# Down-projection of the squared-ReLU MLP on TensorE: a dedicated routine that works on two output tiles per weight block

A Trainium2 kernel in raw Bass, reviewed for correctness before it was run.

## The reference

~~~python
import math
import jax, jax.numpy as jnp
from jax import lax
import numpy as np
D_MODEL = 1024
BATCH = 1
SEQ = 1024
DEPTH = 2
N_MIXERS = 2
EPS = 1e-6
ATTN_HEADS = 16
ATTN_KV_HEADS = 4
ATTN_HEAD_DIM = D_MODEL // ATTN_HEADS
ATTN_GROUP = ATTN_HEADS // ATTN_KV_HEADS
WINDOW = 128
BLOCK = 128
ROPE_THETA = 500000.0
ROPE_DIM = ATTN_HEAD_DIM // 4
Q_W = ATTN_HEADS * ATTN_HEAD_DIM
KV_W = ATTN_KV_HEADS * ATTN_HEAD_DIM
MEM_LEN = 256
MEM_HEADS = 4
MEM_HEAD_DIM = 128
MEM_W = MEM_HEADS * MEM_HEAD_DIM
LRU_WIDTH = D_MODEL
LRU_BLOCKS = 8
LRU_BLOCK_DIM = LRU_WIDTH // LRU_BLOCKS
LRU_C = 8.0
CONV_WIDTH = 4
CONV_LEFT = (CONV_WIDTH - 1) // 2
ATTN_IN_W = Q_W + 2 * KV_W + MEM_W
LRU_IN_W = 2 * LRU_WIDTH + MEM_W
MIX_OUT_W = Q_W + MEM_W
D_FF = 4 * D_MODEL
NEG = -1e30
def rms_norm(x, g):
    xf = x.astype(jnp.float32)
    y = xf * lax.rsqrt(jnp.mean(xf * xf, axis=-1, keepdims=True) + EPS) * g.astype(jnp.float32)
    return y.astype(x.dtype)
def partial_rotary(t, positions):
    half = ROPE_DIM // 2
    inv_freq = ROPE_THETA ** (-2.0 * jnp.arange(half, dtype=jnp.float32) / ROPE_DIM)
    ang = positions.astype(jnp.float32)[..., None] * inv_freq
    cos = jnp.cos(ang)[:, :, None, :]
    sin = jnp.sin(ang)[:, :, None, :]
    tr = t[..., :ROPE_DIM].astype(jnp.float32)
    t1, t2 = tr[..., :half], tr[..., half:]
    rot = jnp.concatenate([t1 * cos - t2 * sin, t2 * cos + t1 * sin], axis=-1)
    return jnp.concatenate([rot.astype(t.dtype), t[..., ROPE_DIM:]], axis=-1)
def window_gqa(q, k, v, sinks):
    B, S = q.shape[0], q.shape[1]
    nb = S // BLOCK
    qb = q.reshape(B, nb, BLOCK, ATTN_KV_HEADS, ATTN_GROUP, ATTN_HEAD_DIM)
    pad = ((0, 0), (BLOCK, BLOCK), (0, 0), (0, 0))
    def bands(t):
        tb = jnp.pad(t, pad).reshape(B, nb + 2, BLOCK, ATTN_KV_HEADS, ATTN_HEAD_DIM)
        return jnp.concatenate([tb[:, :nb], tb[:, 1:nb + 1], tb[:, 2:]], axis=2)
    kb, vb = bands(k), bands(v)
    scores = jnp.einsum('bnqhgd,bnkhd->bnhgqk', qb, kb,
                        preferred_element_type=jnp.float32) * (ATTN_HEAD_DIM ** -0.5)
    q_idx = jnp.arange(BLOCK)
    k_idx = jnp.arange(3 * BLOCK)
    rel = k_idx[None, :] - BLOCK - q_idx[:, None]
    k_abs = jnp.arange(nb)[:, None] * BLOCK - BLOCK + k_idx[None, :]
    mask = (jnp.abs(rel) <= WINDOW)[None] & ((k_abs >= 0) & (k_abs < S))[:, None, :]
    scores = jnp.where(mask[None, :, None, None], scores, NEG)
    s = sinks.astype(jnp.float32).reshape(ATTN_KV_HEADS, ATTN_GROUP)[None, None, :, :, None, None]
    m = jnp.maximum(jnp.max(scores, axis=-1, keepdims=True), s)
    p = jnp.exp(scores - m)
    probs = p / (jnp.sum(p, axis=-1, keepdims=True) + jnp.exp(s - m))
    out = jnp.einsum('bnhgqk,bnkhd->bnqhgd', probs.astype(v.dtype), vb)
    return out.reshape(B, S, Q_W)
def memory_attention(mq, mk, mv):
    B, S = mq.shape[0], mq.shape[1]
    sc = jnp.einsum('bshd,bmhd->bhsm', mq, mk,
                    preferred_element_type=jnp.float32) * (MEM_HEAD_DIM ** -0.5)
    p = jax.nn.softmax(sc, axis=-1)
    out = jnp.einsum('bhsm,bmhd->bshd', p.astype(mv.dtype), mv)
    return out.reshape(B, S, MEM_W)
def centred_depthwise_conv(x, w, b):
    S = x.shape[1]
    xp = jnp.pad(x, ((0, 0), (CONV_LEFT, CONV_WIDTH - 1 - CONV_LEFT), (0, 0)))
    y = b
    for tap in range(CONV_WIDTH):
        y = y + xp[:, tap:tap + S] * w[tap]
    return y
def block_diag_linear(x, w, b):
    B, S = x.shape[0], x.shape[1]
    xr = x.reshape(B, S, LRU_BLOCKS, LRU_BLOCK_DIM)
    return jnp.einsum('bsnd,nde->bsne', xr, w).reshape(B, S, LRU_WIDTH) + b
def _linear_combine(c1, c2):
    a1, b1 = c1
    a2, b2 = c2
    return a1 * a2, a2 * b1 + b2
def rg_lru(x, wa, ba, wx, bx, lam, reverse):
    xf = x.astype(jnp.float32)
    r = jax.nn.sigmoid(block_diag_linear(x, wa, ba).astype(jnp.float32))
    i = jax.nn.sigmoid(block_diag_linear(x, wx, bx).astype(jnp.float32))
    log_a = -LRU_C * r * jax.nn.softplus(-lam.astype(jnp.float32))
    a = jnp.exp(log_a)
    u = jnp.sqrt(-jnp.expm1(2.0 * log_a)) * (i * xf)
    _, h = lax.associative_scan(_linear_combine, (a, u), axis=1, reverse=reverse)
    return h.astype(x.dtype)
def attn_mixer(h, positions, w_in, sinks):
    B, S = h.shape[0], h.shape[1]
    p = h @ w_in
    q, k, v, mq = jnp.split(p, [Q_W, Q_W + KV_W, Q_W + 2 * KV_W], axis=-1)
    q = partial_rotary(q.reshape(B, S, ATTN_HEADS, ATTN_HEAD_DIM), positions)
    k = partial_rotary(k.reshape(B, S, ATTN_KV_HEADS, ATTN_HEAD_DIM), positions)
    v = v.reshape(B, S, ATTN_KV_HEADS, ATTN_HEAD_DIM)
    return window_gqa(q, k, v, sinks), mq.reshape(B, S, MEM_HEADS, MEM_HEAD_DIM)
def lru_mixer(h, w_in, conv_w, conv_b, wa, ba, wx, bx, lam):
    B, S = h.shape[0], h.shape[1]
    p = h @ w_in
    xb, gate, mq = jnp.split(p, [LRU_WIDTH, 2 * LRU_WIDTH], axis=-1)
    xc = centred_depthwise_conv(xb, conv_w, conv_b)
    y = (rg_lru(xc, wa[0], ba[0], wx[0], bx[0], lam[0], False)
         + rg_lru(xc, wa[1], ba[1], wx[1], bx[1], lam[1], True))
    y = y * jax.nn.gelu(gate)
    return y, mq.reshape(B, S, MEM_HEADS, MEM_HEAD_DIM)
def squared_relu_mlp(h, w_up, w_down):
    return jnp.square(jax.nn.relu(h @ w_up)) @ w_down
def first_inputs(seed: int = 0) -> dict:
    key = jax.random.key(seed)
    ks = jax.random.split(key, 24)
    n_attn = (DEPTH + N_MIXERS - 1) // N_MIXERS
    n_lru = DEPTH // N_MIXERS
    f32 = jnp.float32
    def nrm(k, shape, scale):
        return jax.random.normal(k, shape, f32) * scale
    u = jax.random.uniform(ks[20], (n_lru, 2, LRU_WIDTH), f32, minval=0.9, maxval=0.999)
    s = u ** (1.0 / LRU_C)
    lam = jnp.log(s) - jnp.log1p(-s)
    positions = (jnp.arange(SEQ, dtype=jnp.int32)[None, :]
                 + jax.random.randint(ks[21], (BATCH, 1), 0, 1024, dtype=jnp.int32))
    return {
        "x": nrm(ks[0], (BATCH, SEQ, D_MODEL), 1.0),
        "mem": nrm(ks[1], (BATCH, MEM_LEN, D_MODEL), 1.0),
        "positions": positions,
        "mix_norm": 1.0 + nrm(ks[2], (DEPTH, D_MODEL), 0.05),
        "mlp_norm": 1.0 + nrm(ks[3], (DEPTH, D_MODEL), 0.05),
        "mem_norm": 1.0 + nrm(ks[4], (D_MODEL,), 0.05),
        "final_norm": 1.0 + nrm(ks[5], (D_MODEL,), 0.05),
        "w_mem_kv": nrm(ks[6], (DEPTH, D_MODEL, 2 * MEM_W), D_MODEL ** -0.5),
        "w_out": nrm(ks[7], (DEPTH, MIX_OUT_W, D_MODEL), MIX_OUT_W ** -0.5),
        "w_up": nrm(ks[8], (DEPTH, D_MODEL, D_FF), D_MODEL ** -0.5),
        "w_down": nrm(ks[9], (DEPTH, D_FF, D_MODEL), D_FF ** -0.5),
        "attn_w_in": nrm(ks[10], (n_attn, D_MODEL, ATTN_IN_W), D_MODEL ** -0.5),
        "attn_sinks": nrm(ks[11], (n_attn, ATTN_HEADS), 0.5),
        "lru_w_in": nrm(ks[12], (n_lru, D_MODEL, LRU_IN_W), D_MODEL ** -0.5),
        "lru_conv_w": nrm(ks[13], (n_lru, CONV_WIDTH, LRU_WIDTH), CONV_WIDTH ** -0.5),
        "lru_conv_b": nrm(ks[14], (n_lru, LRU_WIDTH), 0.02),
        "lru_wa": nrm(ks[15], (n_lru, 2, LRU_BLOCKS, LRU_BLOCK_DIM, LRU_BLOCK_DIM), LRU_BLOCK_DIM ** -0.5),
        "lru_ba": nrm(ks[16], (n_lru, 2, LRU_WIDTH), 0.02),
        "lru_wx": nrm(ks[17], (n_lru, 2, LRU_BLOCKS, LRU_BLOCK_DIM, LRU_BLOCK_DIM), LRU_BLOCK_DIM ** -0.5),
        "lru_bx": nrm(ks[18], (n_lru, 2, LRU_WIDTH), 0.02),
        "lru_lambda": lam,
    }
def first_block(x, mem, positions, mix_norm, mlp_norm, mem_norm, final_norm, w_mem_kv, w_out,
              w_up, w_down, attn_w_in, attn_sinks, lru_w_in, lru_conv_w, lru_conv_b,
              lru_wa, lru_ba, lru_wx, lru_bx, lru_lambda):
    B = mem.shape[0]
    mem_n = rms_norm(mem, mem_norm)
    for l in range(DEPTH):
        kind = l % N_MIXERS
        j = l // N_MIXERS
        h = rms_norm(x, mix_norm[l])
        kv = mem_n @ w_mem_kv[l]
        mk = kv[..., :MEM_W].reshape(B, MEM_LEN, MEM_HEADS, MEM_HEAD_DIM)
        mv = kv[..., MEM_W:].reshape(B, MEM_LEN, MEM_HEADS, MEM_HEAD_DIM)
        if kind == 0:
            mixed, mq = attn_mixer(h, positions, attn_w_in[j], attn_sinks[j])
        else:
            mixed, mq = lru_mixer(h, lru_w_in[j], lru_conv_w[j], lru_conv_b[j], lru_wa[j],
                                  lru_ba[j], lru_wx[j], lru_bx[j], lru_lambda[j])
        mo = memory_attention(mq, mk, mv)
        x = x + jnp.concatenate([mixed, mo], axis=-1) @ w_out[l]
        x = x + squared_relu_mlp(rms_norm(x, mlp_norm[l]), w_up[l], w_down[l])
    return rms_norm(x, final_norm)
DEPTH_2 = 1
HEAD_DIM = 64
SB_HEADS = 8
SW_HEADS = 8
SW_KV_HEADS = 2
SB_WIDTH = SB_HEADS * HEAD_DIM
SW_WIDTH = SW_HEADS * HEAD_DIM
SW_KV_WIDTH = SW_KV_HEADS * HEAD_DIM
MIX_WIDTH = SB_WIDTH + SW_WIDTH
RMS_EPS = 1e-6
NEG_INF = -1e30
IN_SPLIT_SIZES = (SB_WIDTH, SB_WIDTH, SB_WIDTH, SB_WIDTH, SW_WIDTH, SW_KV_WIDTH, SW_KV_WIDTH, SW_WIDTH)
IN_WIDTH = 4 * SB_WIDTH + 2 * SW_WIDTH + 2 * SW_KV_WIDTH
def rmsnorm(x, g):
    xf = x.astype(jnp.float32)
    y = xf * lax.rsqrt(jnp.mean(xf * xf, axis=-1, keepdims=True) + RMS_EPS)
    return (y * g.astype(jnp.float32)).astype(x.dtype)
def alibi_slopes(n):
    return jnp.asarray([2.0 ** (-8.0 * (h + 1) / n) for h in range(n)], dtype=jnp.float32)
def stick_breaking_attention(q, k, v):
    S, Dh = q.shape[1], q.shape[3]
    scale = Dh ** -0.5
    outs = []
    for start in range(0, S, BLOCK):
        end = start + BLOCK
        qb = q[:, start:end]
        kb = k[:, :end]
        vb = v[:, :end]
        z = jnp.einsum('bqhd,bkhd->bhqk', qb, kb).astype(jnp.float32) * scale
        qpos = start + jnp.arange(BLOCK)[:, None]
        kpos = jnp.arange(end)[None, :]
        causal = kpos < qpos
        log_beta = jax.nn.log_sigmoid(z)
        log_1mb = jnp.where(causal, jax.nn.log_sigmoid(-z), 0.0)
        later = lax.cumsum(log_1mb, axis=3, reverse=True) - log_1mb
        w = jnp.where(causal, jnp.exp(log_beta + later), 0.0)
        outs.append(jnp.einsum('bhqk,bkhd->bqhd', w.astype(v.dtype), vb))
    return jnp.concatenate(outs, axis=1)
def sliding_window_sink_attention(q, k, v, sinks, slopes):
    B, S, H, Dh = q.shape
    Hkv = k.shape[2]
    G = H // Hkv
    nb = S // BLOCK
    qb = q.reshape(B, nb, BLOCK, Hkv, G, Dh)
    def band(t):
        tb = t.reshape(B, nb, BLOCK, Hkv, Dh)
        prev = jnp.pad(tb[:, :-1], ((0, 0), (1, 0), (0, 0), (0, 0), (0, 0)))
        return jnp.concatenate([prev, tb], axis=2)
    kb, vb = band(k), band(v)
    s = jnp.einsum('bnqhgd,bnshd->bhgnqs', qb, kb).astype(jnp.float32) * (Dh ** -0.5)
    r = jnp.arange(BLOCK)[:, None]
    j = jnp.arange(2 * BLOCK)[None, :]
    rel = (BLOCK + r - j)
    kpos = (jnp.arange(nb)[:, None, None] - 1) * BLOCK + j[None]
    valid = (rel >= 0)[None] & (rel < WINDOW)[None] & (kpos >= 0)
    m = slopes.reshape(Hkv, G)[:, :, None, None, None]
    logits = s - m * rel.astype(jnp.float32)
    logits = jnp.where(valid, logits, NEG_INF)
    sink = jnp.broadcast_to(sinks.astype(jnp.float32).reshape(1, Hkv, G, 1, 1, 1),
                            logits.shape[:-1] + (1,))
    p = jax.nn.softmax(jnp.concatenate([logits, sink], axis=-1), axis=-1)[..., :-1]
    o = jnp.einsum('bhgnqs,bnshd->bnqhgd', p.astype(v.dtype), vb)
    return o.reshape(B, S, H, Dh)
def second_inputs(seed: int = 0) -> dict:
    key = jax.random.key(seed)
    ks = jax.random.split(key, 11)
    D = D_MODEL
    x = jax.random.normal(ks[0], (BATCH, SEQ, D), jnp.float32)
    c = jax.random.normal(ks[1], (BATCH, D), jnp.float32)
    w_ada = jax.random.normal(ks[2], (DEPTH_2, D, 3 * D), jnp.float32) * (0.5 * D ** -0.5)
    b_ada = jax.random.normal(ks[3], (DEPTH_2, 3 * D), jnp.float32) * 0.01
    norm_g = 1.0 + 0.01 * jax.random.normal(ks[4], (DEPTH_2, D), jnp.float32)
    w_in = jax.random.normal(ks[5], (DEPTH_2, D, IN_WIDTH), jnp.float32) * (D ** -0.5)
    sinks = jax.random.normal(ks[6], (DEPTH_2, SW_HEADS), jnp.float32) * 0.5
    w_out = jax.random.normal(ks[7], (DEPTH_2, MIX_WIDTH, D), jnp.float32) * (MIX_WIDTH ** -0.5)
    final_g = 1.0 + 0.01 * jax.random.normal(ks[8], (D,), jnp.float32)
    return {"x": x, "c": c, "w_ada": w_ada, "b_ada": b_ada, "norm_g": norm_g,
            "w_in": w_in, "sinks": sinks, "w_out": w_out, "final_g": final_g}
def second_block(x, c, w_ada, b_ada, norm_g, w_in, sinks, w_out, final_g):
    B, S, _ = x.shape
    slopes = alibi_slopes(SW_HEADS)
    offsets = np.cumsum(IN_SPLIT_SIZES)[:-1].tolist()
    cond = jax.nn.silu(c)
    for l in range(DEPTH_2):
        mod = cond @ w_ada[l] + b_ada[l]
        shift, scale, gate = jnp.split(mod, 3, axis=-1)
        h = rmsnorm(x, norm_g[l]) * (1.0 + scale[:, None, :]) + shift[:, None, :]
        proj = h @ w_in[l]
        sb_q, sb_k, sb_v, sb_g, sw_q, sw_k, sw_v, sw_g = jnp.split(proj, offsets, axis=-1)
        y_sb = stick_breaking_attention(
            sb_q.reshape(B, S, SB_HEADS, HEAD_DIM),
            sb_k.reshape(B, S, SB_HEADS, HEAD_DIM),
            sb_v.reshape(B, S, SB_HEADS, HEAD_DIM)).reshape(B, S, SB_WIDTH)
        y_sb = y_sb * jax.nn.silu(sb_g)
        y_sw = sliding_window_sink_attention(
            sw_q.reshape(B, S, SW_HEADS, HEAD_DIM),
            sw_k.reshape(B, S, SW_KV_HEADS, HEAD_DIM),
            sw_v.reshape(B, S, SW_KV_HEADS, HEAD_DIM),
            sinks[l], slopes).reshape(B, S, SW_WIDTH)
        y_sw = y_sw * jax.nn.silu(sw_g)
        y = jnp.concatenate([y_sb, y_sw], axis=-1) @ w_out[l]
        x = x + gate[:, None, :] * y
    return rmsnorm(x, final_g)
def setup_inputs(seed=0):
    out = dict(first_inputs(seed))
    for name, value in second_inputs(seed + 1).items():
        if name != "x":
            out[name + "_2"] = value
    return out
def reference(
    x, mem, positions, mix_norm, mlp_norm, mem_norm, final_norm, w_mem_kv, w_out, w_up, w_down,
    attn_w_in, attn_sinks, lru_w_in, lru_conv_w, lru_conv_b, lru_wa, lru_ba, lru_wx, lru_bx,
    lru_lambda, c_2, w_ada_2, b_ada_2, norm_g_2, w_in_2, sinks_2, w_out_2, final_g_2,
):
    x = first_block(
        x, mem, positions, mix_norm, mlp_norm, mem_norm, final_norm, w_mem_kv, w_out, w_up,
        w_down, attn_w_in, attn_sinks, lru_w_in, lru_conv_w, lru_conv_b, lru_wa, lru_ba, lru_wx,
        lru_bx, lru_lambda,
    )
    return second_block(
        x, c_2, w_ada_2, b_ada_2, norm_g_2, w_in_2, sinks_2, w_out_2, final_g_2,
    )
_drawn_inputs = setup_inputs
def setup_inputs(seed=0):
    import zlib
    import numpy as np
    out = dict(_drawn_inputs(seed))
    spreads = {}
    factors = {'mem_norm': 8.0,
     'attn_sinks': 8.0,
     'lru_ba': 8.0,
     'lru_bx': 8.0,
     'b_ada_2': 8.0,
     'norm_g_2': 8.0,
     'sinks_2': 64.0,
     'final_g_2': 27.767}
    for name, (base, spread) in spreads.items():
        noise = np.random.default_rng([zlib.crc32(name.encode()), seed]).standard_normal(out[name].shape)
        drawn = base * np.exp(spread * noise) if base else spread * noise
        out[name] = __import__('jax').numpy.asarray(drawn.astype(out[name].dtype))
    for name, factor in factors.items():
        out[name] = (out[name] * factor).astype(out[name].dtype)
    return out
~~~

## The kernel before

This version passed the check below.

Parts that the change does not touch are left out, as marked.

~~~python
from contextlib import ExitStack
import numpy as np
import concourse.bass as bass
from concourse import mybir
F32 = mybir.dt.float32
F32R = mybir.dt.float32r
BF16 = mybir.dt.bfloat16
I32 = mybir.dt.int32
ALU = mybir.AluOpType
ACT = mybir.ActivationFunctionType
AX = mybir.AxisListType
KB = 1024
VEC = {}
def _vec_layout():
    at = 0
    for name, n in (("mix_norm0", 8), ("mix_norm1", 8), ("mlp_norm0", 8), ("mlp_norm1", 8), ("mem_norm", 8),
                    ("final_norm", 8), ("norm_g_2", 8), ("final_g_2", 8), ("conv_w", 32), ("conv_b", 8),
                    ("ba", 16), ("bx", 16), ("lam", 16), ("c", 8), ("b_ada", 24), ("sinks", 16), ("sinks2", 8), ("nsinks", 16), ("nsinks2", 8)):
        VEC[name] = at
        at += n
    return at
NVEC = _vec_layout()
EPS = 1e-6
class Tally:
    def __init__(self, nc, ctx):
        self.nc, self.ctx = nc, ctx
        self.sems, self.counts, self.value, self.banks = {}, {}, {}, {}
        self.counting = True
    def sem(self, name):
        if name not in self.sems:
            self.sems[name] = self.ctx.enter_context(self.nc.semaphore(name))
# ... lines 32 to 66 left out
NR, NS, LA = 3, 3, 2
LOW, HIGH = slice(0, 512), slice(512, 1024)
HALF = (LOW, HIGH)
# ... lines 70 to 108 left out
ORDER = _order()
OUT_ORDER = (0, 1, 6, 7, 2, 3, 4, 5)
def program(nc, D, out):
    ctx = ExitStack()
    with ctx:
        def sb(name, shape, dt=F32):
            return ctx.enter_context(nc.sbuf_tensor(name, shape, dt))
        T = Tally(nc, ctx)
        raw = sb("raw", [128, NR, 1024])
        wsp = sb("wsp", [128, NS, 2, 1024], F32R)
        H = sb("H", [128, 2, 8, 1024], F32R)
# ... lines 120 to 129 left out
        PS = ctx.enter_context(nc.psum_tensor("PS", [128, 8, 512], F32))
        names = [0]
        def place(off, shape, dt=F32):
            names[0] += 1
            with ExitStack() as st:
                if off:
                    st.enter_context(nc.sbuf_tensor(f"pad{names[0]}", [128, int(off) // 4], F32))
                return st.enter_context(nc.sbuf_tensor(f"p{names[0]}", shape, dt))
# ... lines 138 to 144 left out
        def fz(ap):
            return ap.bitcast(F32)
        def pair_of(p, N=1024):
            return PS[:, 2 * p:2 * p + 2, :].rearrange("p a b -> p (a b)")[:, 0:N]
        def got(key, N=1024):
            return pair_of(T.banks.get(key, 0), N)
        def load(S, e, b):
            if b >= len(ORDER):
# ... lines 153 to 158 left out
        def split_hi(A, e, upto):
            while A.split <= upto and A.split < len(ORDER):
                b, n = A.split, ORDER[A.split][2] * 128
                for s in A.need(("raw", b), ("spent", b - NS) if b >= NS else None):
                    e.wait_ge(*s)
                e.activation(wsp[:, b % NS, 0, 0:n], raw[:, b % NR, 0:n], ACT.Copy).then_inc(*A.did(("whi", b)))
# ... lines 165 to 177 left out
        def block_lo(V, e, count=1):
            for _ in range(count):
                split_lo(V, e, V.b + LA)
                V.b += 1
        def take_pair(P):
            p = P.pair
            P.pair = (p + 1) % 4
            return p
        def weights(b, j, wi):
            return wsp[:, b % NS, wi, j * 128:j * 128 + 128]
        def begin_block(P, e, name):
            b = P.b
            assert ORDER[b][0] == name, (ORDER[b], name)
# ... lines 191 to 193 left out
            return b
        def three(e, ps, b, j, hi, lo, N, first, end):
            for i, (wi, x) in enumerate(((0, hi), (0, lo), (1, hi))):
                for c in range(0, N, 512):
# ... lines 198 to 200 left out
            return ins
        def pe_project(P, e, name, count, K, rhs, key, held, N=1024, first=None, beside=None):
            per = 8 // K
            for n in range(count):
                p = take_pair(P)
                ps = T.banks[(*key, n)] = p
                ps = pair_of(p, N)
                if n % per == 0:
                    P.now = begin_block(P, e, name)
                b = P.now
                for s in P.need(P.held[2 * p], P.held[2 * p + 1]):
                    e.wait_ge(*s)
                for k in range(K):
                    hi, lo, ready = rhs(k)
                    for s in P.need(ready):
                        e.wait_ge(*s)
                    ins = three(e, ps, b, n % per * K + k, hi, lo, N, k == 0, k == K - 1)
                spent = [("spent", b)] if n % per == per - 1 else []
                ins.then_inc(*P.did((*key, n), *spent))
                P.held[2 * p] = P.held[2 * p + 1] = held(n)
                if n == 0 and first:
                    first()
                if beside:
                    beside(n)
        def pe_rows(P, e, name, C_, T_, lhs, key, held):
            per = 512 // (128 * C_)
            banks = [x for _ in range(T_ // per // 2) for p in [take_pair(P)] for x in (2 * p, 2 * p + 1)]
            T.banks[key] = banks
            n = C_ * 128
            for x in banks:
                for s in P.need(P.held[x]):
                    e.wait_ge(*s)
# ... lines 233 to 236 left out
            for k in range(8):
                j = k * C_ % 8
                if j == 0:
                    P.now = begin_block(P, e, name)
                b = P.now
                hi, lo, ready = lhs(k)
# ... lines 243 to 245 left out
                for t in range(T_):
                    x = banks[t // per]
                    dst = PS[:, x, t % per * n:t % per * n + n]
                    for i, (l, wi) in enumerate(((hi, 0), (hi, 1), (lo, 0))):
                        ins = e.matmul(dst, l[:, t * 128:t * 128 + 128], w[:, wi, :], start=per == 1 and k == 0 and i == 0,
                                       stop=k == 7 and i == 2, skip_group_check=per > 1)
                if j + C_ == 8 and k < 7:
                    ins.then_inc(*P.did(("spent", b)))
            ins.then_inc(*P.did(key, ("spent", b)))
            for x in banks:
                P.held[x] = held
        def row_views(key, C_, T_):
            per = 512 // (128 * C_)
            banks = T.banks.get(key, [0] * 8)
            return [PS[:, banks[t // per], t % per * C_ * 128:(t % per + 1) * C_ * 128] for t in range(T_)]
        def half_block(P, e, b, bank, rhs, hf, k0, k1):
            for k in range(k0, k1):
# ... lines 263 to 266 left out
                for s in P.need(ready):
                    e.wait_ge(*s)
                ins = three(e, PS[:, bank, :], b, k, hi[:, HALF[hf]], lo[:, HALF[hf]], 512, k == 0, k == 7)
            return ins
        def Hk(gen):
            return lambda k: (H[:, 0, k, :], H[:, 1, k, :], [("h", gen, k), ("hl", gen, k)])
        def pe_total(P, e, tag, acc, last_sq, ready, N=1024, one=False):
            p = take_pair(P)
            T.banks["tot", tag] = p
            for s in P.need(ready, ("cf",), P.held[2 * p], P.held[2 * p + 1]):
                e.wait_ge(*s)
            ps = pair_of(p, N)
            for c in range(0, N, 512):
                cs = slice(c, min(N, c + 512))
# ... lines 281 to 337 left out
        MX = place(40 * KB, [128, 8, 256])
# ... lines 339 to 341 left out
        X = place(0, [128, 8, 1024])
        MH = place(64 * KB, [128, 2, 8, 256], F32R)
# ... lines 344 to 346 left out
        MK, MV = place(56 * KB, [128, 4, 256]), place(60 * KB, [128, 2, 512])
        MK1, MV1 = place(0, [128, 4, 256]), place(4 * KB, [128, 2, 512])
        MQ = place(64 * KB, [128, 4, 1024])
        Ct, St, R0 = buf(80), buf(84), buf(88)
        rots = [buf(92), buf(97)]
        MR = buf(51, 256)
# ... lines 353 to 358 left out
        TWO_PI = 6.283185307179586
# ... lines 360 to 362 left out
        MAGIC = 12582912.0
        ROOT0 = (R0, buf(80), buf(92), buf(84))
        ROOTM = (MR, buf(53, 256), buf(54, 256), buf(52, 256))
        SQ0 = (buf(80), [buf(84), buf(92)])
        SQM = (buf(48, 256), mtmp)
# ... lines 368 to 409 left out
        def pe_first(P, e):
            pairs = [take_pair(P), take_pair(P)]
            b0 = P.b
            for k in range(8):
                for j, p in enumerate(pairs):
                    b = b0 + j
                    hi, lo, ready = Hk("x0")(k)
                    for s in P.need(("whi", b), ("wlo", b), ready):
                        e.wait_ge(*s)
                    ins = three(e, pair_of(p), b, k, hi, lo, 1024, k == 0, k == 7)
                    if k == 7:
                        ins.then_inc(*P.did(("q", j, 0), ("spent", b)))
                        P.held[2 * p] = P.held[2 * p + 1] = [("turned", j)]
                        T.banks["q", j, 0] = p
            P.b = b0 + 2
            pe_total(P, e, "x0", SQ0[0], SQ0[1][1], summed("x0"))
            def q_block(n):
                pe_project(P, e, "in0", 1, 8, Hk("x0"), ("q", n), lambda _: [("turned", n)])
            def mem_keys(l, n0):
                pe_project(P, e, f"kv{l}", 2, 8, MHk, ("mkp", l, n0), lambda n: [(f"mk{l}", n0 + n)], N=256)
            def mem_values(l):
                pe_rows(P, e, f"kv{l}", 4, 2, MHk, ("mvp", l), [(f"mv{l}", t) for t in range(2)])
# ... lines 432 to 444 left out
            mem_values(1)
            p = take_pair(P)
            T.banks["rc"] = p
            for s in P.need(roots("x0"), P.held[2 * p]):
                e.wait_ge(*s)
# ... lines 450 to 518 left out
        def dve_first(V, e):
# ... lines 520 to 610 left out
            block_lo(V, e, 4)
            p = T.banks.get("rc", 0)
            for s in V.need(("rcp",)):
                e.wait_ge(*s)
# ... lines 615 to 620 left out
        V_DONE = [*KV0, *KV1]
        def pe_values0(P, e):
            pe_rows(P, e, "in0", 2, 8, Hk("x0"), ("v0",), [("v0t", t) for t in range(8)])
            pe_project(P, e, "in0", 4, 8, Hk("x0"), ("mq0",), lambda n: [("mq0t", n)])
        def act_values0(A, e):
            block_hi(A, e, 2)
# ... lines 627 to 775 left out
        def pe_banded0(P, e):
            for s in P.need(*END0):
                e.wait_ge(*s)
            for u in range(34):
                for j in range(2):
                    hs = 2 * u + j
                    if u < 32:
                        n, kp, half, kbs = UNITS0[u]
                        S = score_view(hs, 128 * len(kbs), True)
# ... lines 785 to 855 left out
        def MO_at(last):
            T_ = [place(o_ * KB, [128, 2, 1024], F32R) for o_ in (32, 40, 48, last)]
# ... lines 858 to 860 left out
        TBM = (4, 5)
        MSCALE = 128 ** -0.5
        FILLS = (2, 2, 2, 2, 2, 2, 1, 1, 1, 1)
        def pe_mem_scores(P, e, tag, u, MQx, MKx, ready):
            S = score_view(u, 256, False)
# ... lines 866 to 902 left out
        def pe_mem0(P, e):
# ... lines 904 to 906 left out
            def fill():
                n, hf = fills.pop(0)
                if hf == 0:
                    P.now = begin_block(P, e, "out0")
                ins = half_block(P, e, P.now, 7, H_out0, hf, 0, 8)
                ins.then_inc(*P.did(("xp", 0, n, hf), *([("spent", P.now)] if hf else [])))
                P.held[7] = [("xa", 0, n, hf)]
            for u in range(10):
# ... lines 915 to 923 left out
            for b in range(4):
                P.held[b] = [("exp", "m0", 6 + b // 2)]
            pe_project(P, e, "out0", 8, 4, MOk(MO0, "m0"), ("xo", 0), lambda n: [("xb", 0, n)])
        def act_mem0(A, e):
            for s in A.need(*END1):
# ... lines 929 to 934 left out
            for u in range(10):
                if u < 8:
                    act_exps(A, e, "m0", u, 4, score_view(u, 256, False), MSCALE, [PbM0[:, u % 2, i, :] for i in range(4)], False,
                             ("tp", "m0", u - 2, 1) if u > 1 else None)
                if FILLS[u] > 1:
                    fill()
                if u >= 2:
                    act_mem_out(A, e, "m0", u - 2, MO0, None)
                if 1 <= u <= 8:
                    act_copy(A, e, "m0", u - 1, 0, PTM0, TBM, ("pv", "m0", u - 2) if u > 1 else None)
                fill()
            ln_exp(e)
            act_out_rest(A, e, 0)
        def dve_mem0(V, e):
            for s in V.need(*END1):
                e.wait_ge(*s)
            fills = [(n, hf) for n in range(8) for hf in range(2)]
            def fill():
                n, hf = fills.pop(0)
                split_lo(V, e, V.b + LA)
                V.b += hf
                dve_x_half(V, e, 0, n, hf)
            for u in range(10):
                if 1 <= u <= 8:
                    dve_normalise(V, e, "m0", u - 1, 4, [(i, PbM0[:, (u - 1) % 2, i, :]) for i in range(4)], False)
                if u < 8:
                    dve_stats(V, e, "m0", u, 4, score_view(u, 256, False), MSCALE, None, ("pn", "m0", u - 3) if u > 2 else None)
                if FILLS[u] > 1:
                    fill()
                if u >= 2:
                    dve_mem_out(V, e, "m0", u - 2, MO0)
                if 1 <= u <= 8:
                    dve_copy(V, e, "m0", u - 1, 1, PTM0, TBM, ("pv", "m0", u - 2) if u > 1 else None)
                fill()
            dve_out_rest(V, e, 0)
        def dve_x_half(V, e, l, n, hf):
            cs = HALF[hf]
            for s in V.need(("xp", l, n, hf), ("xa", l, n, 0) if hf else ("xl", l, n)):
                e.wait_ge(*s)
            e.tensor_tensor(X[:, n, cs], X[:, n, cs], PS[:, 7, :], ALU.add).then_inc(*V.did(("xa", l, n, hf)))
        SQX = (buf(76), [buf(88), buf(92)])
        ROOTX = (buf(72), buf(76), buf(68), buf(64))
        def act_out_rest(A, e, l):
            for n in range(8):
                if n % 2 == 0:
                    block_hi(A, e)
                act_square(A, e, ("x", l), n, *SQX, X[:, n, :], [("xb", l, n)])
                act_high(A, e, ("m", l), n, X[:, n, :], C(f"mlp_norm{l}", n), None)
        def dve_out_rest(V, e, l):
            for n in range(8):
                if n % 2 == 0:
                    block_lo(V, e)
                for s in V.need(("xo", l, n), ("xa", l, n, 1)):
                    e.wait_ge(*s)
                e.tensor_tensor(X[:, n, :], X[:, n, :], got(("xo", l, n)), ALU.add).then_inc(*V.did(("xb", l, n)))
                dve_sum(V, e, ("x", l), n, *SQX)
                dve_low(V, e, ("m", l), n, X[:, n, :], C(f"mlp_norm{l}", n))
        U = [place(32 * KB, [128, 2, 4, 1024], F32R) for _ in range(2)]
        tb, qb = buf(64), buf(68)
        acc3 = place(80 * KB, [128, 3, 1024])
        ada_raw = place(92 * KB, [128, 1024])
        SQ1 = (buf(76), [buf(64), buf(68)])
        def sp_mlp0(S, e):
            j = 0
            for g in range(6):
                for more in (1, 1, 1, 5):
                    for s in S.need([("uh", 0, 0, 0), ("ul", 0, 0, 0)] if j == 0 else ("ada", j - 1)):
                        e.wait_ge(*s)
                    e.dma_start(ada_raw[:, :], D["ada"][j, :, :]).then_inc(*S.sent("s_ada", ("adaraw", j)))
                    j += 1
                    for _ in range(more):
                        load(S, e, S.b)
                        S.b += 1
            for _ in range(12):
                load(S, e, S.b)
                S.b += 1
            for k in range(8):
                for s in S.need(("xd", 0, 7, k)):
                    e.wait_ge(*s)
                e.dma_start(D["spill"][:, k, :], X[:, k, :]).then_inc(*S.sent(f"s_sp1{k}", ("spill1", k)))
                if k % 2:
                    load(S, e, S.b)
                    S.b += 1
        def pe_up(P, e, l, g, first):
            pe_project(P, e, f"up{l}", 4, 8, Hk(("m", l)), ("up", l, g), lambda n: [("tb", l, g, n)], first=first)
        def pe_mlp(P, e, l, beside):
            def total():
                pe_total(P, e, ("x", l), SQX[0], SQX[1][1], summed(("x", l)))
            for g in range(8):
                pe_up(P, e, l, g, total if g == 0 else None)
                if l == 1 and g == 7:
                    return
                pe_project(P, e, f"dn{l}", 8, 4,
                           lambda k: (U[l][:, 0, k, :], U[l][:, 1, k, :], [("uh", l, g, k), ("ul", l, g, k)]),
                           ("dn", l, g), lambda n: [("xd", l, g, n)], beside=beside if g == 6 else None)
        def pe_mod(P, e, n):
            p = take_pair(P)
            T.banks["mod", n] = p
            for s in P.need(P.held[2 * p], [("ada", 21 + t) for t in range(3)]):
                e.wait_ge(*s)
            for i, j in enumerate(range(3 * n, 3 * n + 3)):
                ins = e.matmul(PS[:, 2 * p, i:i + 1], acc3[:, j // 8, j % 8 * 128:j % 8 * 128 + 128], ones[:, 0:1],
                               start=True, stop=True)
            ins.then_inc(*P.did(("modp", n)))
            P.held[2 * p] = [("mod", n)]
        def act_up(A, e, l, g):
            for n in range(4):
                block_hi(A, e)
                if g == 0 and n == 0:
                    act_root(A, e, ("x", l), *ROOTX[1:])
                for s in A.need(("qb", l, g, n), ("dn", l, g - 1, 7) if g else None):
                    e.wait_ge(*s)
                e.activation(U[l][:, 0, n, :], qb, ACT.Copy).then_inc(*A.did(("uh", l, g, n)))
        def act_mlp(A, e, l):
            ln_exp(e)
            for g in range(8):
                act_up(A, e, l, g)
                if l == 1 and g == 7:
                    return
                for n in range(8):
                    if n % 2 == 0:
                        block_hi(A, e)
                    if l == 0 and g == 7:
                        act_high(A, e, "l1", n, X[:, n, :], C("mix_norm1", n), [("xd", 0, 7, n), ("up", 0, 7, 3)])
                        act_square(A, e, "l1", n, *SQ1, X[:, n, :], None)
        def dve_up(V, e, l, g, after):
            for n in range(4):
                block_lo(V, e)
                if g == 0 and n == 0:
                    dve_mean(V, e, ("x", l), ROOTX[3])
                    dve_root(V, e, ("x", l), *ROOTX)
                i = 4 * g + n
                for s in V.need(("up", l, g, n), roots(("x", l)), ("qb", l, *divmod(i - 1, 4)) if i else None):
                    e.wait_ge(*s)
                e.tensor_tensor(tb, got(("up", l, g, n)), ROOTX[0], ALU.mult).then_inc(*V.did(("tb", l, g, n)))
                for s in V.need(("tb", l, g, n), ("ul", l, *divmod(i - 1, 4)) if i else None):
                    e.wait_ge(*s)
                e.scalar_tensor_tensor(out=qb, in0=tb, scalar=0.0, in1=tb, op0=ALU.max, op1=ALU.mult).then_inc(*V.did(("qb", l, g, n)))
                for s in V.need(("uh", l, g, n)):
                    e.wait_ge(*s)
                e.tensor_tensor(U[l][:, 1, n, :], qb, fz(U[l][:, 0, n, :]), ALU.subtract).then_inc(*V.did(("ul", l, g, n)))
                if after:
                    after(i)
        def dve_ada(V, e, j):
            if j >= 24:
                return
            k, t = divmod(j, 3)
            for s in V.need(("adaraw", j), ("cond",), ("ada", j - 3) if k else None):
                e.wait_ge(*s)
            if k == 0:
                ins = e.tensor_scalar(acc3[:, t, :], ada_raw[:, :], cond[:, k:k + 1], None, ALU.mult)
            else:
                ins = e.scalar_tensor_tensor(out=acc3[:, t, :], in0=ada_raw[:, :], scalar=cond[:, k:k + 1], in1=acc3[:, t, :],
                                             op0=ALU.mult, op1=ALU.add)
            ins.then_inc(*V.did(("ada", j)))
        def dve_mlp(V, e, l):
            for g in range(8):
                dve_up(V, e, l, g, (lambda i: dve_ada(V, e, i)) if l == 0 else None)
                if l == 1 and g == 7:
                    return
                for n in range(8):
                    if n % 2 == 0:
                        block_lo(V, e)
                    for s in V.need(("dn", l, g, n), ("xd", l, g - 1, n) if g else ("xb", l, n)):
                        e.wait_ge(*s)
                    e.tensor_tensor(X[:, n, :], X[:, n, :], got(("dn", l, g, n)), ALU.add).then_inc(*V.did(("xd", l, g, n)))
                    if l == 0 and g == 6:
                        p = T.banks.get(("mod", n), 0)
                        for s in V.need(("modp", n)):
                            e.wait_ge(*s)
                        e.tensor_tensor(modT[:, 3 * n:3 * n + 3], PS[:, 2 * p, 0:3], C("b_ada", 3 * n, 3), ALU.add).then_inc(*V.did(("mod", n)))
                    if l == 0 and g == 7:
                        dve_low(V, e, "l1", n, X[:, n, :], C("mix_norm1", n))
                        dve_sum(V, e, "l1", n, *SQ1)
        def act_cond(A, e):
            for s in A.need(("vec",)):
                e.wait_ge(*s)
            e.activation(ct, C("c", 0, 8), ACT.Tanh, scale=0.5).then_inc(*A.did(("cth",)))
        def dve_cond(V, e):
            for s in V.need(("cth",)):
# ... lines 1115 to 1119 left out
        Y = place(32 * KB, [128, 8, 1024])
# ... lines 1121 to 1130 left out
        X_GONE = [*(("spill1", k) for k in range(8)), *(("h", "l1", k) for k in range(8)), *(("hl", "l1", k) for k in range(8)),
                  ("sum", "l1", 6), ("sq", "l1", 7)]
        LRU_R = [*roots("l1"), *X_GONE]
        LRU_END = [("y", 7), ("gates", 7, 3), ("o1", 7, 1), ("xs", 7), ("xsh", 7)]
        def G_of(n):
            return Y[:, n + 1, :] if n < 7 else g_last
        def pe_lru(P, e):
            def lru_x(n, first=None):
                pe_project(P, e, "in1", 1, 8, H1, ("lx", n), lambda _: [("xbp", n)], first=first)
            lru_x(0, lambda: pe_total(P, e, "l1", SQ1[0], SQ1[1][1], summed("l1")))
            for n in range(8):
                pe_project(P, e, "in1", 1, 8, H1, ("lg", n), lambda _: [("G0", n)])
                if n < 7:
                    lru_x(n + 1)
                b = begin_block(P, e, "lruw")
                for gi in range(4):
                    p = take_pair(P)
                    T.banks["gates", n, gi] = p
                    for s in P.need(("xs", n), ("xsh", n), P.held[2 * p], P.held[2 * p + 1]):
                        e.wait_ge(*s)
                    ins = three(e, pair_of(p), b, gi, xs[:, 0, :], xs[:, 1, :], 1024, True, True)
                    ins.then_inc(*P.did(("gates", n, gi), *([("spent", b)] if gi == 3 else [])))
                    P.held[2 * p] = P.held[2 * p + 1] = [("ti" if gi % 2 else "tr", n, gi // 2)]
        def act_lru(A, e):
# ... lines 1155 to 1329 left out
        def pe_mem1(P, e):
            pe_project(P, e, "in1", 2, 8, H1, ("mqp",), lambda n: [("mq1", n)])
            pe_project(P, e, "in1", 2, 8, H1, ("mql",), lambda n: [("mq1", 2 + n, 0)], N=512)
            todo = list(enumerate(TODO1))
            def fill():
# ... lines 1335 to 1337 left out
                if i < 6 or i % 2 == 0:
                    P.now = begin_block(P, e, name)
                spent = [("spent", P.now)] if next_after(i) else []
                if name == "in1":
                    ins = half_block(P, e, P.now, 7, H1, hf, 0, 8)
                    ins.then_inc(*P.did(("mqh", n), *spent))
                    P.held[7] = [("mq1", n, 1)]
                else:
                    ins = half_block(P, e, P.now, 7, lambda k: (H[:, 0, k, :], H[:, 1, k, :], [("yh", k, hf), ("yl", k, hf)]), hf, 0, 8)
                    ins.then_inc(*P.did(("xp", 1, n, hf), *spent))
                    P.held[7] = [("xa", 1, n, hf)]
            for u in range(11):
# ... lines 1350 to 1358 left out
            for b in range(4):
                P.held[b] = [("exp", "m1", 6 + b // 2)]
            pe_project(P, e, "out1", 8, 4, MOk(MO1, "m1"), ("xo", 1), lambda n: [("xb", 1, n)])
        def act_mem1(A, e):
            for _ in range(4):
# ... lines 1364 to 1448 left out
        SQ = place(32 * KB, [128, 4, 1024])
        sqs = [buf(64), buf(68), buf(84), buf(88)]
        accs = [buf(76), buf(80)]
        NEXT = (2, 3, 4, 5, 6, 7, 0, 1)
        UPS, UEND = ("up", 1, 7, 3), ("ul", 1, 7, 3)
        PE_UP = ("qc", 6)
# ... lines 1455 to 1464 left out
        def pe_halves(P, e):
            b0 = P.b
            def dn(i, n, hf, b):
                p = take_pair(P)
                T.banks["dh", hf, i] = p
                for s in P.need(("whi", b), ("wlo", b), P.held[2 * p], P.held[2 * p + 1]):
                    e.wait_ge(*s)
                for k in range(4):
                    for s in P.need(("uh", 1, 7, k), ("ul", 1, 7, k)):
                        e.wait_ge(*s)
                    ins = three(e, PS[:, 2 * p, :], b, n % 2 * 4 + k, U[1][:, 0, k, HALF[hf]], U[1][:, 1, k, HALF[hf]], 512, k == 0, k == 3)
                ins.then_inc(*P.did(("dh", hf, i), *([("spent", b)] if (hf == 0 and i == 1) or (hf == 1 and i % 2) else [])))
                P.held[2 * p] = P.held[2 * p + 1] = [("xe", hf, i)]
            def count(i):
# ... lines 1479 to 1481 left out
            for i in range(8):
                dn(i, i, 0, b0 + i // 2)
            bank7 = [*P.held[6], *P.held[7]]
            for i, n in enumerate(NEXT):
                dn(i, n, 1, b0 + 1 + i // 2)
                if i:
                    count(i - 1)
                if i == 1:
                    p, q = take_pair(P), take_pair(P)
                    T.banks["tp0"] = (p, q)
                    for s in P.need(("qp", 0, 7, 0), P.held[2 * p], P.held[2 * p + 1]):
                        e.wait_ge(*s)
# ... lines 1494 to 1500 left out
            def sums():
                count(7)
                p = take_pair(P)
                T.banks["tp1"] = p
                for s in P.need(("qp", 1, 7, 0), P.held[2 * p], P.held[2 * p + 1]):
                    e.wait_ge(*s)
                e.matmul(PS[:, 2 * p, :], ones, accs[0][:, HIGH], start=True, stop=True).then_inc(*P.did(("tot2", 1)))
                P.held[2 * p] = P.held[2 * p + 1] = [("m2", 1)]
            def two_blocks(hf, each):
                b = P.b
                pairs = [take_pair(P), take_pair(P)]
                for k in range(8):
                    for x, p in enumerate(pairs):
                        hi, lo, ready = mod_k(hf)(k)
                        for s in P.need(("whi", b + x), ("wlo", b + x), ready, [P.held[2 * p], P.held[2 * p + 1]] if k == 0 else None):
                            e.wait_ge(*s)
                        ins = three(e, PS[:, 2 * p, :], b + x, k, hi, lo, 512, k == 0, k == 7)
                        if k == 7:
                            ins.then_inc(*P.did(("tb2", hf, x), ("spent", b + x)))
                            T.banks["tb2", hf, x] = p
                    if each:
                        each(k)
                P.b = b + 2
                for x, p in enumerate(pairs):
                    P.held[2 * p] = P.held[2 * p + 1] = [("sq2", hf, x)]
            two_blocks(0, lambda k: sums() if k == 2 else None)
            pe_project(P, e, "in2", 2, 8, mod_k(0), ("sqp", 0), lambda n: [("sq2", 0, 2 + n)], N=512)
            two_blocks(1, None)
            pe_project(P, e, "in2", 2, 8, mod_k(1), ("sqp", 1), lambda n: [("sq2", 1, 2 + n)], N=512)
            P.held[7] = [*P.held[7], ("m2", 1)]
        def act_halves(A, e):
# ... lines 1532 to 1606 left out
        def dve_halves(V, e):
            b0 = V.b
            def added(i, n, hf):
                cs = HALF[hf]
                for s in V.need(("dh", hf, i), ("xd", 1, 6, n)):
                    e.wait_ge(*s)
                p = T.banks.get(("dh", hf, i), 0)
                e.tensor_tensor(X[:, n, cs], X[:, n, cs], PS[:, 2 * p, :], ALU.add).then_inc(*V.did(("xe", hf, i)))
            def plus(i, hf, which):
# ... lines 1616 to 1621 left out
            def means(hf):
                cs = HALF[hf]
                p, q = T.banks.get("tp0", (0, 0)) if hf == 0 else (T.banks.get("tp1", 0), 0)
                bank = PS[:, 7, :] if hf else PS[:, 2 * q, :]
                for s in V.need(("tot2", hf)):
# ... lines 1627 to 1710 left out
        SK = place(48 * KB, [128, 2, 1024])
        wk0 = place(56 * KB, [128, 1, 1024])
        SV = place(64 * KB, [128, 8, 4, 128])
        SG = place(0, [128, 2, 1024])
        WQ = place(8 * KB, [128, 4, 1024])
# ... lines 1716 to 1733 left out
        def pe_keys2(P, e):
            pe_project(P, e, "in2", 1, 8, H2, ("wkp",), lambda n: [("wk0",)])
            pe_rows(P, e, "in2", 1, 8, H2, ("wvp",), [("wv0", t_) for t_ in range(8)])
            pe_project(P, e, "in2", 1, 8, H2, ("skp",), lambda n: [("sk0",)])
            pe_rows(P, e, "in2", 4, 8, H2, ("svp",), [("sv", t_) for t_ in range(8)])
        def act_keys2(A, e):
# ... lines 1740 to 1774 left out
        KEYS_OUT = [*(("spill2", k) for k in range(8)), ("wkout",), ("wvout",)]
# ... lines 1776 to 1781 left out
        STEPS = [(pr, hf, kb) for pr in range(4) for hf in range(2) for kb in range(4 * hf + 3, -1, -1)]
        N_S = len(STEPS)
        WORK = [("gate", 0), ("keys", 1), ("gate", 1), ("keys", 2), ("gate", 2), ("query", 0), ("keys", 3), ("gate", 3),
                ("query", 1), ("query", 2), ("query", 3)]
        WORK = [(kind, x, hf) for kind, x in WORK for hf in range(2)] + [("ahead", 0, 0), ("ahead", 1, 0)]
# ... lines 1787 to 1797 left out
        def pe_stick(P, e):
# ... lines 1799 to 1852 left out
            for s in range(N_S + 3):
# ... lines 1854 to 1862 left out
                if i < len(WORK):
                    kind, x, hf = WORK[i]
                    if s % 2 == 0:
                        if hf == 0:
                            P.now = begin_block(P, e, "in2")
                        half_block(P, e, P.now, 6 + i % 2, H2, hf, 0, 4)
                    else:
                        ins = half_block(P, e, P.now, 6 + i % 2, H2, hf, 4, 8)
                        ins.then_inc(*P.did(("item", i), *([("spent", P.now)] if hf or kind == "ahead" else [])))
                        P.held[6 + i % 2] = [("out", i)] if kind != "ahead" else [("wg", x, 0)]
            for par in range(2):
                P.held[2 + par] = opened[par]
            P.held[0] = P.held[1] = [("zc", N_S - 1)]
            for t_, bank in ((2, 4), (3, 5)):
                b = begin_block(P, e, "in2")
                half_block(P, e, b, bank, H2, 0, 0, 8).then_inc(*P.did(("item", 22 + t_), ("spent", b)))
                P.held[bank] = [("wg", t_, 0)]
        def work_block(E_, s):
# ... lines 1881 to 1972 left out
        WK = place(56 * KB, [128, 1, 1024])
        WV = place(60 * KB, [128, 8, 1, 128])
        WG = place(64 * KB, [128, 4, 1024])
# ... lines 1976 to 1978 left out
        UNITSW = [(n, 0, half, window_keys(n, (-1, 0))) for n in range(8) for half in range(2)]
        SQL = (buf(48)[:, LOW], [buf(52)[:, LOW], buf(52)[:, HIGH]])
        SQH = (buf(48)[:, HIGH], [buf(96)[:, LOW], buf(96)[:, HIGH]])
        JOBS = [("gate", t_, 1) for t_ in range(4)] + [("out", i, 0) for i in range(4)]
        JOB_UNITS = [u for u in range(18) if u not in (9, 10)]
# ... lines 1984 to 2041 left out
        def pe_last(P, e):
            for u in range(19):
                if u < 16:
                    n, kp, half, kbs = UNITSW[u]
                    S = score_view(u, 128 * len(kbs), False)
# ... lines 2047 to 2052 left out
                if job_at(u):
                    (kind, i, hf), part = job_at(u)
                    if part == 0:
                        P.now = begin_block(P, e, "in2" if kind == "gate" else "out2")
                    ins = half_block(P, e, P.now, 7, H2 if kind == "gate" else out_in(0), hf, 4 * part, 4 * part + 4)
                    if part:
                        ins.then_inc(*P.did(("gj" if kind == "gate" else "oj", i), ("spent", P.now)))
                        P.held[7] = [("wg", i, 1) if kind == "gate" else ("xj", i)]
                if 2 <= u < 18:
# ... lines 2062 to 2065 left out
            for b in range(4):
                P.held[b] = [("exp", "w", 14 + b // 2)]
            pe_project(P, e, "out2", 4, 8, out_half(0), ("o2", 0), lambda n: [("xz", 0, 4 + n)], N=512)
            def root(n):
                if n == 1:
                    pe_total(P, e, "low", SQL[0], SQL[1][1], summed("low"), 512)
            pe_project(P, e, "out2", 8, 8, out_half(1), ("o2", 1), lambda n: [("xz", 1, n)], N=512, beside=root)
            pe_total(P, e, "high", SQH[0], SQH[1][1], summed("high"), 512)
        def act_last(A, e):
# ... lines 2075 to 2287 left out
def _pieces(W):
    K, N = W.shape
    P = W.reshape(K // 128, 128, N // 128, 128).transpose(2, 0, 1, 3).reshape(-1, 128, 128)
# ... lines 2291 to 2293 left out
def _rows(W):
    K, N = W.shape
    return _pack(W.reshape(K // 128, 128, N // 128, 128).transpose(0, 2, 1, 3).reshape(-1, 128, 128))
def _down(W):
    P = W.reshape(8, 4, 128, 8, 128).transpose(0, 3, 1, 2, 4).reshape(-1, 128, 128)
# ... lines 2299 to 2322 left out
def kernel(**inputs):
    import concourse.bacc as _bacc
    from concourse.bass_utils import run_bass_kernel_spmd as _run
    I = {k: np.asarray(v) for k, v in inputs.items()}
# ... lines 2327 to 2371 left out
    for name, a in arrays.items():
        a = np.ascontiguousarray(a)
        sent[f"in_{name}_dram"] = a
        D[name] = nc.dram_tensor(f"in_{name}_dram", a.shape, mybir.dt.from_np(a.dtype), kind="ExternalInput").ap()
    D["mk"] = nc.dram_tensor("mk_dram", (128, 4, 256), F32).ap()
    D["mv"] = nc.dram_tensor("mv_dram", (128, 2, 512), F32).ap()
    D["wk"] = nc.dram_tensor("wk_dram", (128, 1024), F32).ap()
    D["wv"] = nc.dram_tensor("wv_dram", (128, 8, 128), F32).ap()
    D["spill"] = nc.dram_tensor("spill_dram", (128, 8, 1024), F32).ap()
    out = nc.dram_tensor("out_0_dram", (128, 8, 1024), F32, kind="ExternalOutput").ap()
# ... lines 2382 to 2386 left out
~~~

## The change

Each group's down-projection starts while the last of its four activation tiles is still being produced. The generic projection would stall on that tile inside the first output, so a dedicated routine takes two PSUM pairs per weight block. For the first block it runs k = 0, 1, 2 for both outputs before it needs k = 3. The remaining blocks keep the old order, and the per-output side work on the modulation vector stays interleaved after each output.

~~~diff
--- before.py
+++ after.py
@@ -1016,18 +1016,37 @@
                     load(S, e, S.b)
                     S.b += 1
         def pe_up(P, e, l, g, first):
             pe_project(P, e, f"up{l}", 4, 8, Hk(("m", l)), ("up", l, g), lambda n: [("tb", l, g, n)], first=first)
+        def pe_down(P, e, l, g, beside):
+            for n in range(0, 8, 2):
+                b = begin_block(P, e, f"dn{l}")
+                pairs = [take_pair(P), take_pair(P)]
+                turns = [(k, x) for x in range(2) for k in range(4)]
+                if n == 0:
+                    turns = [(k, x) for x in range(2) for k in range(3)] + [(3, 0), (3, 1)]
+                for k, x in turns:
+                    p = pairs[x]
+                    if k == 0:
+                        for s in P.need(P.held[2 * p], P.held[2 * p + 1]):
+                            e.wait_ge(*s)
+                    for s in P.need(("uh", l, g, k), ("ul", l, g, k)):
+                        e.wait_ge(*s)
+                    ins = three(e, pair_of(p), b, 4 * x + k, U[l][:, 0, k, :], U[l][:, 1, k, :], 1024, k == 0, k == 3)
+                    if k == 3:
+                        ins.then_inc(*P.did(("dn", l, g, n + x), *([("spent", b)] if x else [])))
+                        T.banks["dn", l, g, n + x] = p
+                        P.held[2 * p] = P.held[2 * p + 1] = [("xd", l, g, n + x)]
+                        if beside:
+                            beside(n + x)
         def pe_mlp(P, e, l, beside):
             def total():
                 pe_total(P, e, ("x", l), SQX[0], SQX[1][1], summed(("x", l)))
             for g in range(8):
                 pe_up(P, e, l, g, total if g == 0 else None)
                 if l == 1 and g == 7:
                     return
-                pe_project(P, e, f"dn{l}", 8, 4,
-                           lambda k: (U[l][:, 0, k, :], U[l][:, 1, k, :], [("uh", l, g, k), ("ul", l, g, k)]),
-                           ("dn", l, g), lambda n: [("xd", l, g, n)], beside=beside if g == 6 else None)
+                pe_down(P, e, l, g, beside if g == 6 else None)
         def pe_mod(P, e, n):
             p = take_pair(P)
             T.banks["mod", n] = p
             for s in P.need(P.held[2 * p], [("ada", 21 + t) for t in range(3)]):
~~~

## The check

The check is the build for the chip, then a run in the instruction-level simulator with its race detector on. The run must end, and the outputs must be finite and agree with the reference within bounds. The ways it can end:

A. it passes
B. a data race: two accesses to the same memory (SBUF, PSUM or DRAM) that nothing orders, a PSUM bank conflict among them
C. a semaphore race: a wait that different increments can meet, or an increment or clear that is not ordered with a wait and can change what the wait sees
D. deadlock or hang: instructions wait on each other for ever, whether the build finds the cycle, the simulator stops, or the run times out
E. NaN or inf turns up in an output or on the way
F. wrong values: finite, but they differ from the reference by more than the check allows
G. a read of memory that was never written or still holds another tile's data, or an access out of bounds
H. the build refuses the kernel: no space, an operand or instruction that the hardware rules do not allow, or a check of the builder such as low-precision accumulation
I. the chip stops the program with an error

## The review, before the run

**PSUM pairs taken early (highest risk).** `pairs = [take_pair(P), take_pair(P)]` reserves the second pair before the first output ends, while `beside` (presumably `pe_mod` in layer 0) also takes pairs.
- There are four pairs. With side work in group 6, a block uses a and a+1 for outputs, then a+2 and a+3 for the two `pe_mod` calls.
- The call after `(3, 0)` therefore gets a+2, never the half-accumulated a+1.
- The next block returns to a and a+1, held by `("xd", l, g, n)` and `("xd", l, g, n+1)`. Both holds are set before `beside` runs.
- `pe_mod` updates only `P.held[2 * p]`. The odd bank keeps its older `tb` hold, which is still true because `pe_mod` never writes that bank.
- Pairs per group are unchanged: 4+8, or 4+16 with side work, plus one for the total in group 0. Later code sees the same rotation.

**New waits before output 0 completes.** In the first block, `dn` 0 now also waits for the second pair to be free.
- In groups 1 to 7 the four `up` outputs sit on a..a+3, so `dn` 0 and 1 wait on `tb` 0 and `tb` 1.
- In group 0 the total takes one extra pair: up0=a, total=a+1, up1=a+2, up2=a+3, up3=a. So `dn` 0 takes the total's pair and `dn` 1 takes up1's.
- DVE releases all of these before it waits for `("dn", l, g, 0)`, so no cycle appears.
- In group 6, PE issues dn0, modp0, dn1, modp1, dn2. DVE consumes xd0, mod0, xd1, mod1, xd2. The dn2 wait is on xd0 and the modp2 wait is on mod0, both already reachable. `ada` 21..23 finish in group 5.

**Weight blocks.** `begin_block` runs once per two outputs, as `per = 8 // 4` did.
- The index `4 * x + k` equals the former `n % per * K + k`.
- `("spent", b)` rides on `(3, 1)` or the last x=1 matmul, after all eight pieces have been read.
- With NS = 3 and LA = 2, the split of block b+2 needs `spent` b-1. The first `dn` block is split during up2, the second during up3, and the fourth needs only `spent` of the first. No deadlock.
- `P.now` is no longer set here. Every visible later user sets it before reading it.

**Accumulation.** Two groups are open at once in the first block.
- They lie in different banks. The Trainium skill's PSUM page limits the clearing by a first matmul to its own bank, so neither group clears the other.
- `pe_mod` writes a third pair with `start=True`.
- `pe_first` already interleaves two pairs the same way and passed.
- Start is at k = 0 and stop at k = 3 for each x. The k order within an output is unchanged, so the sums should not change.

**U reuse.** ACT overwrites `U` for the next group after `("dn", l, g - 1, 7)`.
- Output 7 is still the last reader in PE order.
- DVE's low half follows `uh`.
- Reads at k = 0..2 while tile 3 is written touch other slices, and each k keeps its own `uh`/`ul` wait. The wait for k = 3 stands before `(3, 0)`.

**Semaphores and keys.** Keys `("dn", l, g, n + x)` match what `got` and the DVE waits use.
- Each is signalled once, eight per group, in ascending order. `modp` n still falls between `dn` n and `dn` n+1.
- `T.banks["dn", ...]` is set for each output under the same key.
- `P.need` with bare tuples is already used in `pe_halves`.

**DVE reading PSUM.** DVE adds pair 0 while PE writes pair 1. The banks differ, so there is no conflict.

**Checked and safe.** Shapes (`pair_of(p)`, N = 1024), dtypes, SBUF placement, and the layer 1 return before `pe_down` at group 7 are all fine.

The least trusted place is group 6, where the side work's pairs interleave with the two reserved ones. The pair and hold trace above closes it.

Chances: A 95%, B 1%, C 0.5%, D 2%, E 0.2%, F 0.6%, G 0.2%, H 0.4%, I 0.1%.

Forecast: A.

## The result

The version passed the check. It also gave the right result on a Trainium2 chip.

## Which parts matter

Each of these was run through the same check:

- the change without its part at lines 1027 to 1029 (from `pe_project(P, e, f"dn{l}", 8, 4,`) of the kernel before: passed the check

## Why

The change moves matmuls within the first weight block of each down-projection. The check and the chip run both came out right. The partial run left out only the edit at the call, so `pe_down` was defined but never called. Its pass says nothing about `pe_down`; the full run is the evidence for it.

**Two open outputs.** In the block with `n == 0`, the order is k = 0, 1, 2 for output 0, the same for output 1, then `(3, 0), (3, 1)`. Both accumulations are open at once, but `pairs = [take_pair(P), take_pair(P)]` gives them different pairs, hence different banks. By the Trainium skill's PSUM page, a first matmul clears written-bits only in its own bank. Each half of an output fills a whole bank, so had the two shared one, output 1's start would have overwritten output 0's partial sum, and `(3, 0)` would have added to output 1's.

**Side work in group 6.** Call the pairs a to a+3.
- The four `up` outputs use all four; outputs 0 and 1 take a and a+1.
- `beside(0)` runs after `(3, 0)`, while a+1 is open. `pe_mod` calls `take_pair` and gets a+2, because a+1 is already reserved. The second call gets a+3, and the next block returns to a and a+1.
- Those are guarded by `P.held[2 * p] = P.held[2 * p + 1] = [("xd", l, g, n + x)]`.
- Reserving fewer pairs than are open would have let `pe_mod` write into an unfinished output.

**Earlier waits.** Output 0 of the first block now finishes only after pair a+1 is free as well.
- In groups after group 0 that means `("tb", l, g, 1)`; in group 0 it is also `tb` 1, because the total shifts the pairs by one.
- `dve_up` signals all four `tb` before DVE waits for `("dn", l, g, 0)`, so no cycle forms.
- In group 6, PE signals dn0, modp0, dn1, modp1, and `dve_mlp` in layer 0 answers with xd0, mod0, xd1, mod1 in that order.

**Weight slot.** `*([("spent", b)] if x else [])` puts the release on output 1's last matmul. In every block this is the last of the eight products read from `wsp[b % NS]`. Swapping `(3, 0)` and `(3, 1)` while keeping this line would signal `spent` with `(3, 0)` still to read, and the split of block b+3 could then overwrite those weights.

**Operands and values.** `4 * x + k` equals the old `n % per * K + k` with per = 2 and K = 4; without `4 * x`, output 1 would use output 0's weights. Each product still waits for its own `("uh", l, g, k), ("ul", l, g, k)`, and k rises within an output, so its order of addition is unchanged. The next group's writes to `U` still wait for `("dn", l, g - 1, 7)`, the last reader in TensorE order.

The bodies of `begin_block`, `three` and the `Tally` methods are partly left out, as is the `beside` that `pe_mlp` receives. That it is `pe_mod` is inferred from `dve_mlp` waiting for `modp` in group 6 of layer 0. No timing is shown, so the evidence does not settle whether the new order saves any.

## On a chip

The check looks for PSUM bank conflicts in simulation; on silicon, the Trainium skill's PSUM page says, a collision is an error and is not arbitrated. Here the version also gave the right result on a Trainium2 chip, which shows no harm from one in the run made but does not by itself prove that none can occur; whether the reordering is faster rests on nothing shown.

## The review in hindsight

The forecast of A was right. The deciding step was counting pairs in group 6: "The call after `(3, 0)` therefore gets a+2, never the half-accumulated a+1." In `pe_down` this is the one place where a second user of the pair rotation enters while an output is open. The review followed it through the next block's holds.

The second step that mattered was checking the earlier wait against DVE's order, with group 0 counted separately because of the extra pair for the total. It also tied the weight release to the last matmul that reads the block.

Two slips are immaterial. "Both holds are set before `beside` runs" is not so for the call after a block's first output: the hold on the second pair is set after `(3, 1)`, which is still before the next block. And "groups 1 to 7" holds only for layer 0, since layer 1 returns before a down-projection in group 7, as the review itself notes at the end.

## What to carry to other kernels

When matmuls of two outputs are interleaved, count the PSUM pairs with every other user of the rotation included, above all work issued while an output is still open. Check that no group's first matmul (`start=True`) falls in a bank and quadrant where another group is still open, and that the weight slot's release sits on the last matmul that reads it in the new order. Check also that a wait moved earlier depends only on work the other engine does before it needs this output. A run in which the new routine is never called says nothing about what the routine does when called.
